# A change to a kernel

A Trainium2 kernel in raw Bass. Each change is traced through the code before it is run; then its result is given, and at the end why.

## The inputs

From the reference program:

~~~python
D_MODEL = 1024
BATCH = 1
SEQ = 512
DEPTH = 1
DEC_BATCH = 1
DEC_SEQ = 32
PAST_LEN = 256
CHUNK = 64
REC_BLOCK = CHUNK // 4
HG_HEADS = 4
HG_DK = 128
HG_DV = 128
GDN_HEADS = 4
GDN_DK = 128
GDN_DV = 128
CONV_W = 4
D_FF = -(-(8 * D_MODEL) // (3 * 256)) * 256
N_MOD = 6
EPS = 1e-6
HG_QK = HG_HEADS * HG_DK
HG_V = HG_HEADS * HG_DV
GDN_QK = GDN_HEADS * GDN_DK
GDN_V = GDN_HEADS * GDN_DV
CONV_CH = 2 * GDN_QK + GDN_V
IN_SIZES = (HG_QK, HG_QK, HG_V, HG_V, GDN_QK, GDN_QK, GDN_V, GDN_HEADS, GDN_HEADS, GDN_V, D_MODEL, D_MODEL)
D_IN = 2 * HG_QK + 2 * HG_V + 2 * GDN_QK + 2 * GDN_V + 2 * GDN_HEADS + 2 * D_MODEL
kernel_name = "hybrid_hgrn2_gdn_streaming_step"
_drawn_inputs = setup_inputs
def setup_inputs(seed: int = 0) -> dict:
    key = jax.random.key(seed)
    ks = jax.random.split(key, 24)
    nrm = lambda k, shape, scale: jax.random.normal(k, shape, jnp.float32) * scale
    dt = jnp.exp(jax.random.uniform(ks[15], (DEPTH, GDN_HEADS), jnp.float32, math.log(1e-3), math.log(1e-1)))
    return {
        "x_prompt": nrm(ks[0], (BATCH, SEQ, D_MODEL), 1.0),
        "x_sample": nrm(ks[1], (DEC_BATCH, DEC_SEQ, D_MODEL), 1.0),
        "state_hgrn": nrm(ks[2], (DEPTH, DEC_BATCH, HG_HEADS, HG_DK, HG_DV), 0.5),
        "state_gdn": nrm(ks[3], (DEPTH, DEC_BATCH, GDN_HEADS, GDN_DK, GDN_DV), 0.1),
        "state_conv": nrm(ks[4], (DEPTH, DEC_BATCH, CONV_W - 1, CONV_CH), 1.0),
        "c_prompt": nrm(ks[5], (BATCH, D_MODEL), 1.0),
        "c_sample": nrm(ks[6], (DEC_BATCH, D_MODEL), 1.0),
        "w_ada": nrm(ks[7], (DEPTH, D_MODEL, N_MOD * D_MODEL), 0.5 * D_MODEL ** -0.5),
        "b_ada": nrm(ks[8], (DEPTH, N_MOD * D_MODEL), 0.02),
        "norm_mix": 1.0 + nrm(ks[9], (DEPTH, D_MODEL), 0.02),
        "w_in": nrm(ks[10], (DEPTH, D_MODEL, D_IN), D_MODEL ** -0.5),
        "hg_lb": nrm(ks[11], (DEPTH, HG_QK), 1.0),
        "hg_norm": 1.0 + nrm(ks[12], (DEPTH, HG_DV), 0.02),
        "conv_w": nrm(ks[13], (DEPTH, CONV_W, CONV_CH), CONV_W ** -0.5),
        "gdn_a_log": jnp.log(jax.random.uniform(ks[14], (DEPTH, GDN_HEADS), jnp.float32, 1.0, 16.0)),
        "gdn_dt_bias": dt + jnp.log(-jnp.expm1(-dt)),
        "gdn_norm": 1.0 + nrm(ks[16], (DEPTH, GDN_DV), 0.02),
        "w_proj_a": nrm(ks[17], (DEPTH, HG_V, D_MODEL), HG_V ** -0.5),
        "w_proj_b": nrm(ks[18], (DEPTH, GDN_V, D_MODEL), GDN_V ** -0.5),
        "w_out": nrm(ks[19], (DEPTH, D_MODEL, D_MODEL), D_MODEL ** -0.5),
        "norm_ffn": 1.0 + nrm(ks[20], (DEPTH, D_MODEL), 0.02),
        "w_up": nrm(ks[21], (DEPTH, D_MODEL, 2 * D_FF), D_MODEL ** -0.5),
        "w_down": nrm(ks[22], (DEPTH, D_FF, D_MODEL), D_FF ** -0.5),
        "final_norm": 1.0 + nrm(ks[23], (D_MODEL,), 0.02),
    }
def setup_inputs(seed=0):
    import zlib
    import numpy as np
    out = dict(_drawn_inputs(seed))
    spreads = {}
    factors = {'state_hgrn': 4.965, 'hg_norm': 8.0, 'gdn_norm': 8.0, 'norm_ffn': 8.0, 'final_norm': 2.903}
    for name, (base, spread) in spreads.items():
        noise = np.random.default_rng([zlib.crc32(name.encode()), seed]).standard_normal(out[name].shape)
        drawn = base * np.exp(spread * noise) if base else spread * noise
        out[name] = jnp.asarray(drawn.astype(out[name].dtype))
    for name, factor in factors.items():
        out[name] = (out[name] * factor).astype(out[name].dtype)
    return out
~~~

## The kernel

This version passes the check below. Parts that the changes do not touch are left out, as marked.

~~~python
from contextlib import ExitStack
import numpy as np
import concourse.bass as bass
from concourse import mybir
F32 = mybir.dt.float32
F32R = mybir.dt.float32r
U32 = mybir.dt.uint32
ALU = mybir.AluOpType
ACT = mybir.ActivationFunctionType
P = 128
D = 1024
KD = D // P
SEQ, DEC = 512, 32
TOK = SEQ + DEC
HALF = TOK // 2
NH = 4
CONV_W = 4
D_FF = 2816
KF = D_FF // P
QUAD = 32
# ... lines 21 to 23 left out
N_CHUNK = SEQ // P
CHUNKS = N_CHUNK + 1
FILLS = [(0, 1), (2, 3), (4,)]
QSCALE = float(P) ** -0.5
EARLY = 4
THIRDS = [range(0, 3), range(3, 6), range(6, KD)]
# ... lines 30 to 45 stand in the diff
BETWEEN = [
    (('g_x', 0, 0), 1), (('g_y', 0, 2), 1), (('g_y', 0, 4), 4), (('g_y', 0, 6), 2), (('g_u', 0, 0), 3),
# ... lines 48 to 67 left out
ROW = TOK + 8
# ... lines 69 to 76 left out
    def __init__(self, w, nk, src, k0, group, first, last, m=P, cols=None):
        self.w, self.nk, self.src, self.k0, self.group = w, nk, src, k0, group
        self.first, self.last, self.m, self.cols = first, last, m, cols or m
def make_plan(t):
    jobs, groups, plan, quicks = [], [], [], []
    def tile(w, c0, m=P):
        return w[:, c0:c0 + m].rearrange("(k p) m -> p k m", p=P)
    def add(kind, arg, parts):
        g = len(groups)
        for n, part in enumerate(parts):
# ... lines 87 to 92 left out
        add(kind, arg, [dict(w=tile(t["w_in"], c0), nk=KD, src="h", k0=0)])
    def do(name, *arg):
        plan.append((name, *arg))
# ... lines 96 to 142 left out
        left = list(parts)
# ... lines 144 to 159 left out
        plan.extend(s for s in steps if s[0] not in ("job", "half"))
# ... lines 161 to 188 left out
    gagb = lambda: add("gagb", 0, [dict(w=t["w_in"][:, 3584:3584 + 2 * NH].rearrange("(k p) m -> p k m", p=P),
                                         nk=KD, src="h", k0=0, m=QUAD + NH, cols=2 * NH)])
# ... lines 191 to 250 left out
    for k, m, inside, after in (("b", EARLY - 1, O_ORDER[0:1], O_ORDER[1:3]), ("a", EARLY, O_ORDER[3:4], O_ORDER[4:6]),
                                ("b", EARLY, O_ORDER[6:7], O_ORDER[7:8])):
# ... lines 253 to 266 left out
    for m in range(KD):
        add("out", m, [dict(w=tile(t["w_out"], m * P), nk=KD, src="y", k0=0)])
    plan.insert(len(plan) - 1, ("split", len(jobs) + 1))
# ... lines 270 to 275 stand in the diff
        for c0 in (0, D_FF):
# ... lines 277 to 285 stand in the diff
            nxt = u + 1 if u < us[-1] else None
            for p in range(len(PRODUCTS)):
                do("q_mul", u, p)
            if u > us[0]:
                do("q_a", u - 1, 0)
                do("q_hi", u, "d")
# ... lines 292 to 322 left out
            if nxt is not None:
                do("q_hi", nxt, 3)
                do("q_lo", nxt, 3)
            do("q_silu", u, 0)
        do("q_a", us[-1], 0)
        do("q_ahi", us[-1])
        do("q_alo", us[-1])
# ... lines 330 to 352 stand in the diff
        add("down", m, [dict(w=t["w_down"][k0 * P:(k0 + nk) * P, m * P:(m + 1) * P].rearrange("(k p) m -> p k m", p=P),
                             nk=nk, src="a", k0=k0) for k0, nk in ((PART, KD), (PART + KD, KF - PART - KD))])
# ... lines 355 to 360 left out
        plan.extend(s for s in steps if s[0] == "job")
# ... lines 362 to 371 left out
        while plan[at][0] not in stops:
# ... lines 373 to 393 left out
        if plan[n][0] in ("g_norm", "onorm"):
# ... lines 395 to 406 left out
    for before, count in BETWEEN:
        at = next(i for i, x in enumerate(plan) if key(x) == before)
# ... lines 409 to 430 left out
def build(nc, t, outs):
    jobs, groups, plan, quicks = make_plan(t)
# ... lines 433 to 441 left out
    for kind, _, _ in groups:
# ... lines 443 to 445 left out
    split = [i for i in range(len(jobs)) if i not in quick_at]
# ... lines 447 to 451 left out
    ending = len(groups) - 1
# ... lines 453 to 460 left out
    order = [nth(n) for n in range(len(plan))]
# ... lines 462 to 466 left out
    with ctx:
        def sb(name, shape, dt=F32):
            return ctx.enter_context(nc.sbuf_tensor(name, shape, dt))
        def sem(name):
            return ctx.enter_context(nc.semaphore(name))
# ... lines 472 to 479 left out
        mod = sb("mod", [P, 6 * KD, 2])
        gain = sb("gain", [P, 2, KD])
# ... lines 482 to 488 left out
        h_hi = sb("h_hi", [P, KD, ROW], F32R)
        h_lo = sb("h_lo", [P, KD, ROW], F32R)
# ... lines 491 to 495 left out
        val = sb("val", [P, 2, TOK])
        base = (nc.sbuf_base + 31) // 32 * 32
        room = 229344 - base
        where = dict(rec=base, mix=base, ffn=base)
        def at(phase, name, shape, dt=F32, off=None):
            if off is None:
                off = where[phase]
                where[phase] = off + (int(np.prod(shape[1:])) * 4 + 31) // 32 * 32
                assert where[phase] <= base + room, (phase, name, where[phase] - base, room)
            return nc.alloc_sbuf_tensor_at(name, shape, dt, offset=off)
        row, tile = TOK * 4, CHUNKS * 2 * P * 4
        xT = at("rec", "xT", [P, KD, TOK])
# ... lines 508 to 580 left out
        where["mix"] += 2 * KD * row
        o_hi = at("mix", "o_hi", [P, 2 * NH, TOK], F32R)
        o_lo = at("mix", "o_lo", [P, 2 * NH, TOK], F32R)
        gate = at("mix", "gate", [P, 2, TOK])
        ya = at("mix", "ya", [P, 2, TOK])
# ... lines 586 to 591 stand in the diff
        x7_lo = at("ffn", "x7_lo", [P, 7, KP, HALF], F32R)
        x7 = at("ffn", "x7", [P, 7, KP, HALF], off=x7_at + 7 * KP * HALF * 4)
        ytok = at("ffn", "ytok", [P, CHUNKS, D], off=x7_at)
        sum_hi = at("ffn", "sum_hi", [P, 4, KP, P], F32R)
        sum_lo = at("ffn", "sum_lo", [P, 4, KP, P], F32R)
# ... lines 597 to 603 left out
        b12 = at("ffn", "b12", [P, KP, HALF], off=near + 2 * 2 * row)
        w_aside["ffn"] = (at("ffn", "up0_hi", [P, KD, P], F32R, off=near + 3 * 2 * row),
                          at("ffn", "up0_lo", [P, KD, P], F32R, off=near + 3 * 2 * row + KD * P * 4))
        ff_shift = at("ffn", "ff_shift", [P, 2, 2, 2])
        g_act = sq
        partial = nc.alloc_sbuf_tensor_at("partial", [P, 4, HALF], F32, offset=rn_at)
        def a_tile(m):
            j = m if m < PART else m - PART
            return a_near[:, j, :, :] if j < 5 else a_far[:, j - 5, :, :]
# ... lines 613 to 616 left out
        src = dict(h=(h_hi, h_lo), o=(o_hi, o_lo), y=(y_hi, y_lo), h2=(h_hi, h_lo))
# ... lines 618 to 628 left out
        G = ctx.enter_context(nc.psum_tensor("G", [P, 2, 2, 512], F32))
# ... lines 630 to 658 left out
        silu_done = sem("silu_done")
        rn_ready = sem("rn_ready")
        rn_used = sem("rn_used")
        val_ready = sem("val_ready")
        hi_ready = sem("hi_ready")
        lo_ready = sem("lo_ready")
# ... lines 665 to 693 left out
        x_scaled = sem("x_scaled")
        x_shifted = sem("x_shifted")
        x_summed = sem("x_summed")
        x7_hi_done = sem("x7_hi_done")
        x7_lo_done = sem("x7_lo_done")
        sum_ready = dict(pool=sem("sum_ready_pool"), dve=sem("sum_ready_dve"))
        q_hi_done = sem("q_hi_done")
        q_lo_done = sem("q_lo_done")
        q_done = sem("q_done")
        q_kept = sem("q_kept")
        q_out = sem("q_out")
# ... lines 705 to 718 left out
        def bc(ap, n):
            return ap.unsqueeze(len(ap.shape)).broadcast_to([*ap.shape, n])
# ... lines 721 to 727 stand in the diff
            who, k = freed[n]
            eng.wait_ge(bank_user[who], k)
        def wait_slot(eng, g):
            who, k = slot_freed[g]
            eng.wait_ge(slot_user[who], k)
# ... lines 733 to 738 left out
        GROUPS = [slice(0, SEQ), slice(SEQ, TOK)]
# ... lines 740 to 748 left out
        def spot(*step):
            return plan.index(step)
# ... lines 751 to 767 left out
        groups_at = {(kind, arg): g for g, (kind, arg, _) in enumerate(groups)}
# ... lines 769 to 776 left out
            return pair if name[0] == "g" else 2 + pair
        run_first = {}
# ... lines 779 to 798 stand in the diff
            eng.wait_ge(sum_ready[who], len(own) * u + own.index(what) + 1)
        def sum_of(u, what):
# ... lines 801 to 803 left out
        def a_no(u):
            return 4 * KD + quicks[u][1]
# ... lines 806 to 809 left out
        def _(sp):
# ... lines 811 to 814 left out
            def load(i):
                if i - RAW in quick_at:
                    u, h = quick_at[i - RAW]
                    sp.wait_ge(q_lo_done, 6 * u + 5 + h)
# ... lines 819 to 849 left out
        for i, job in enumerate(jobs):
# ... lines 851 to 935 left out
        def _(act):
            steps = [0]
            pend = []
            seen = dict(conv=0, og=0, val=0)
# ... lines 940 to 948 left out
            def split_weights(i):
# ... lines 950 to 959 left out
                    act.wait_ge(job_done, i - 2)
                elif nth_ring[i] >= 2:
# ... lines 962 to 972 stand in the diff
                dst = pend.pop()
                act.wait_ge(cy_ready, seen["conv"])
                loaded[0] = "silu"
                act.activation(dst[:, 0:SEQ], cy[:, 0:SEQ], ACT.Silu)
                act.activation(dst[:, SEQ:TOK], cy[:, SMP:SMP + DEC], ACT.Silu).then_inc(conv_ready, 1)
            def rnorm(n, count):
                q, bank = norms[n], first_fill[n]
                dst = rn[:, q % 2, :]
                ln_exp_tables()
                if q >= 2:
                    act.wait_ge(rn_used, q - 1)
                for k, cols_ in enumerate(GROUPS):
                    act.wait_ge(fill_done, bank + k + 1)
                    act.activation(dst[:, cols_], R[:, (bank + k) % 4, 0:cols_.stop - cols_.start], ACT.Ln,
                                   bias=eps[:, 0:1], scale=1.0 / count).then_inc(bank_user["act"], 1)
                wait_bank(act, bank + 1)
                act.activation(dst, dst, ACT.Exp, scale=-0.5).then_inc(rn_ready, 1)
            def read_banks(n, k0, pieces, func=ACT.Copy, scale=1.0):
                for k, (dst, view) in enumerate(pieces):
                    act.wait_ge(fill_done, first_fill[n] + k0 + k + 1)
# ... lines 993 to 1006 left out
            for n, step in enumerate(plan):
                name, a = step[0], step[1:]
# ... lines 1009 to 1028 stand in the diff
                    hi = quick_weights(u, what)[0]
                    if what == "g":
                        wait_weights(act, i)
                        act.wait_ge(job_done, ring[nth_ring[i] - 2] + 1)
                        act.activation(hi, raw[:, i % RAW, :, :], ACT.Copy).then_inc(q_hi_done, 1)
                    elif what == "d":
# ... lines 1035 to 1037 left out
                        act.activation(hi, raw_block(u, 2, 2), ACT.Copy).then_inc(q_hi_done, 1)
                    else:
                        wait_sum(act, u, what)
                        act.activation(hi, w_sum[:, what - 1, :, :], ACT.Copy).then_inc(q_hi_done, 1)
                elif name == "q_read":
                    u, r = a
                    act.wait_ge(q_done, 7 * u + READS[r] + 1)
# ... lines 1045 to 1051 stand in the diff
                    act.wait_ge(q_out, 3 * u + (3, 1)[h])
                    loaded[0] = "silu"
                    x = q_halves(g_act[:, u % 2, :])[h]
                    act.activation(x, x, ACT.Silu).then_inc(q_silu_done, 1)
                elif name == "q_ahi":
                    v = a_no(a[0])
                    act.wait_ge(val_ready, v + 1)
                    act.activation(a_tile(quicks[a[0]][1])[:, 0, :], val[:, v % 2, :], ACT.Copy).then_inc(hi_ready, 1)
# ... lines 1060 to 1104 left out
                elif name == "h1":
                    act.wait_ge(gain_ready, a[0] + 1)
                    for k in (2 * a[0], 2 * a[0] + 1):
                        seen["val"] += 1
                        for g, cols_ in enumerate(GROUPS):
                            ins = act.activation(h_hi[:, k, cols_], xT[:, k, cols_], ACT.Identity,
                                                 bias=mod[:, k, g:g + 1], scale=gain[:, g, k:k + 1])
# ... lines 1112 to 1180 left out
                elif name == "tail":
# ... lines 1182 to 1194 left out
                    cols_ = slice((KD - 1) * P, D)
# ... lines 1196 to 1210 left out
                elif name == "evac":
                    g = a[0]
                    kind, arg, _ = groups[g]
# ... lines 1214 to 1240 left out
                    elif kind in ("hi", "hq"):
                        pair, h = arg
                        wait_group(act, g)
                        dst = inp[:, pair, h, :]
# ... lines 1245 to 1253 left out
                    elif kind == "og":
                        if arg == NH:
                            act.wait_ge(cy_ready, 12)
                        elif arg == 0:
                            wait_bank(act, last_bank[spot("g_o", 1, 3)])
# ... lines 1259 to 1262 left out
                    elif kind == "gate":
                        k, m = (0, 1)[arg[0] == "b"], arg[1]
                        if m == 0:
                            wait_bank(act, last_bank[spot("g_o", 1, 3)])
# ... lines 1267 to 1269 left out
                        elif m > EARLY:
                            wait_slot(act, groups_at[("pa", "pb")[k], m - 1])
                        wait_group(act, g)
                        loaded[0] = "sigmoid"
                        act.activation(halves(gate_row(k, m)), slot_view(g), ACT.Sigmoid)\
                            .then_inc(slot_user["act"], 1)
                    elif kind == "pa":
                        if arg == 0:
# ... lines 1278 to 1284 stand in the diff
                        for grp, cols_ in enumerate(GROUPS):
# ... lines 1286 to 1296 stand in the diff
            later = []
            seen = dict(val=0, conv=0, u=0, s=0)
# ... lines 1299 to 1304 left out
            def split_weights(i):
                job = jobs[i]
                dve.wait_ge(w_hi_done, nth_split[i] + 1)
                if i == gab:
                    hi, lo = weights(i)
                    for q in range(2):
                        at_ = slice(q * QUAD, q * QUAD + NH)
                        ins = dve.tensor_tensor(lo[:, :, at_], raw[:, i % RAW, :, q * NH:(q + 1) * NH],
                                                hi[:, :, at_].bitcast(F32), ALU.subtract)
                    ins.then_inc(w_lo_done, 1)
                    return
                hi, lo = (w[:, 0:job.nk, 0:job.m] for w in weights(i))
                dve.tensor_tensor(lo, raw[:, i % RAW, 0:job.nk, 0:job.m], hi.bitcast(F32),
# ... lines 1318 to 1340 stand in the diff
            def bank(n, k):
                dve.wait_ge(fill_done, first_fill[n] + k + 1)
                return (first_fill[n] + k) % 4
            def copy_packed(n, dst, mask, lv):
# ... lines 1345 to 1366 left out
            for n, step in enumerate(plan):
                name, a = step[0], step[1:]
                if name in ("job", "duo", "split_next"):
                    if a[-1] == out0:
                        low_parts()
                    if follows.get(a[-1]) not in (None, *early) and (name == "split_next" or a[-1] not in woven):
# ... lines 1373 to 1401 stand in the diff
                    u, what = a
                    i = quicks[u][0]
# ... lines 1404 to 1409 left out
                    dve.tensor_tensor(w_sum[:, what - 1, :, :], *sum_of(u, what), ALU.add).then_inc(sum_ready["dve"], 1)
                elif name == "q_lo":
# ... lines 1412 to 1418 stand in the diff
                    dve.tensor_tensor(lo, x, hi.bitcast(F32), ALU.subtract).then_inc(q_lo_done, 1)
                elif name == "q_c12":
                    u = a[0]
                    low_parts()
                    dve.wait_ge(q_done, 7 * u + 4)
                    dve.wait_ge(q_kept, 4 * u + 3)
                    dve.tensor_tensor(q_halves(g_act[:, u % 2, :])[1], q_bank(u, "y"), partial[:, 2, :], ALU.add)\
                        .then_inc(q_out, 1)
                elif name == "q_c22":
                    u = a[0]
                    dve.wait_ge(q_kept, 4 * u + 4)
                    dve.tensor_tensor(q_halves(val[:, a_no(u) % 2, :])[1], partial[:, 3, :], partial[:, 1, :], ALU.add)\
                        .then_inc(q_out, 1)
                elif name == "q_c11":
                    u = a[0]
                    dve.wait_ge(q_done, 7 * u + 6)
                    dve.tensor_tensor(q_halves(g_act[:, u % 2, :])[0], q_bank(u, "z"), partial[:, 0, :], ALU.add)\
                        .then_inc(q_out, 1)
                elif name == "q_a":
# ... lines 1438 to 1440 left out
                    if h:
                        dve.wait_ge(q_out, 3 * u + 2)
# ... lines 1443 to 1446 left out
                elif name == "q_alo":
                    v = a_no(a[0])
                    hi, lo = (a_tile(quicks[a[0]][1])[:, part, :] for part in range(2))
# ... lines 1450 to 1497 left out
                elif name == "ada_part":
                    u, g = a
                    half = u // ADA_TILES
# ... lines 1501 to 1662 left out
                elif name in ("g_o", "h_o"):
# ... lines 1664 to 1674 left out
                    for h in range(2):
# ... lines 1676 to 1678 left out
                        else:
                            last = (c + 1) * P - 1 if c < N_CHUNK else TOK - 1
# ... lines 1681 to 1715 left out
                elif name == "o_sq":
                    hd = a[0]
                    wait_bank(dve, last_bank[spot("h_o" if hd < NH else "g_o", hd % NH // 2, 3)])
# ... lines 1719 to 1724 left out
                elif name == "ogate":
# ... lines 1726 to 1730 left out
                    wait_slot(dve, groups_at["og", hd])
                    dve.tensor_tensor(x, o[:, hd, :], og_row(hd), ALU.mult).then_inc(val_ready, 1)
                    low_parts(1)
                elif name == "last":
                    if a[0] == 0:
                        dve.wait_ge(half_done, 1)
                    else:
                        wait_group(dve, ending)
                    whole, spans = LAST[a[0]]
# ... lines 1740 to 1746 stand in the diff
                    dve.tensor_tensor(sq[:, 0, span], xT[:, m, span], xT[:, m, span], ALU.mult).then_inc(acc_ready, 1)
                    if a[0] == 0:
                        dve.wait_ge(fill_done, last_bank[spot("y_t", m - 2)] + 1)
                    dve.tensor_scalar(val[:, m % 2, span], xT[:, m, span],
                                      vT[:, NA + VB["final"] + m:NA + VB["final"] + m + 1], None,
                                      ALU.mult).then_inc(yT_ready, 1)
                elif name == "tail":
                    dve.wait_ge(tok_rn, a[0] + 1)
                    wait_bank(dve, last_bank[spot("y_t", KD - 2)])
                    for c in TAIL[a[0]][::2]:
                        L = length(c)
                        dve.tensor_scalar(ytok[0:L, c, 0:D - P], ytok[0:L, c, 0:D - P], rn_tok[0:L, 2 * c:2 * c + 1], None,
                                          ALU.mult).then_inc(y_scaled["dve"], 1)
# ... lines 1760 to 1766 stand in the diff
                        dve.wait_ge(sp_log, 1)
                        dve.tensor_scalar(vec4[:, 3:4], vec4[:, 2:3], -1.0, None, ALU.mult)
                        ga = acc[0:NH, :]
                        dve.tensor_scalar(rows[:, 0, :], ga, vec4[:, 0:1], 0.0, ALU.add, ALU.max)
                        link(dve.tensor_scalar(rows[:, 1, :], ga, vec4[:, 0:1], None, ALU.add))
                        dve.scalar_tensor_tensor(rows[:, 1, :], rows[:, 0, :], -2.0, rows[:, 1, :], ALU.mult,
                                                 ALU.add).then_inc(x_rows, 1)
                    elif kind in ("pa", "pb"):
                        wait_group(dve, g)
                        k = 0 if kind == "pa" else 1
                        wait_slot(dve, groups_at["gate", ("ab"[k], arg)])
# ... lines 1778 to 1782 left out
                        if kind == "pa":
                            x = new_val(y_hi[:, arg, :], y_lo[:, arg, :])
                            dve.tensor_tensor(x, ya[:, 0, :], ya[:, 1, :], ALU.add).then_inc(val_ready, 1)
                    elif g != ending and kind in ("out", "down", "down_a"):
# ... lines 1787 to 1790 left out
                        for grp, half, inside, cols_ in PIECES:
                            ins = dve.scalar_tensor_tensor(xT[:, arg, cols_], G[:, s, half, inside],
                                                           mod[:, v * KD + arg, grp:grp + 1], xT[:, arg, cols_],
                                                           ALU.mult, ALU.add)
# ... lines 1795 to 1801 stand in the diff
                            ins.then_inc(val_ready, 1)
                        if kind != "down_a":
                            add_square(arg, 1 if kind == "out" else 2)
                        if kind == "out" and arg == KD - 1:
                            low_parts()
                        if kind == "down":
                            if arg >= 2:
                                dve.wait_ge(fill_done, last_bank[spot("y_t", arg - 2)] + 1)
# ... lines 1810 to 1812 left out
                    elif kind == "ffg":
                        if arg == 0:
                            mean_rn = rnorm(spot("sums"))
                        wait_group(dve, g)
                        dve.tensor_tensor(halves(g_act[:, arg % 2, :]), slot_view(g), halves(mean_rn), ALU.mult)
# ... lines 1818 to 1832 stand in the diff
            def fill(n, k, products):
                f = first_fill[n] + k
# ... lines 1835 to 1839 left out
            def products(*parts, ks=None):
                for k in range(jobs[parts[0][0]].nk) if ks is None else ks:
                    for i, half in parts:
                        job = jobs[i]
# ... lines 1844 to 1850 stand in the diff
                            pe.wait_ge(lo_ready, need)
                            seen["lo"] = need
                        wh, wl = (w[:, k, 0:job.m] for w in weights(i))
                        xh, xl = moving(job, k, cols_)
# ... lines 1855 to 1875 left out
            def wait_lv(pair, lv):
                wait_bank(pe, last_bank[spot("g_y", pair, lv)])
            pe.wait_ge(ident_in, 16)
            for n, step in enumerate(plan):
                name, a = step[0], step[1:]
                if name == "job":
                    i = a[0]
                    job = jobs[i]
# ... lines 1884 to 1896 stand in the diff
                    else:
                        products((a[0], 1), ks=THIRDS[0] if a[0] in woven else None)
                elif name == "more":
                    products((a[0], a[1]), ks=THIRDS[a[2]])
                elif name == "q_mul":
                    u, p = a
                    first = run_first[u]
                    what, b = PRODUCTS[p]
                    bank = "xyxyxzx"[p]
                    if p == 0:
                        if u < first + 2:
                            wait_slot(pe, groups_before[first] - 2 + u - first)
                        else:
                            pe.wait_ge(val_ready, a_no(u - 2) + 1)
                    elif p == 1 and u > first:
                        pe.wait_ge(q_out, 3 * (u - 1) + 1)
                    elif p == 5:
                        if u == first:
                            wait_slot(pe, groups_before[first] - 1)
                        else:
# ... lines 1917 to 1925 stand in the diff
                    out = q_bank(u, bank)
                    for k in range(KP):
                        wh, wl = hi[:, k, :], lo[:, k, :]
# ... lines 1929 to 1940 left out
                elif name == "first_chunks":
                    wait_slot(pe, jobs[a[0]].group - 2)
# ... lines 1943 to 2169 left out
    low = np.stack([m[0:QUAD, 0:QUAD].T for m in levels[:LAST_SMALL + 1]], 1)
    low = np.tile(low, (P // QUAD, 1, 1)).astype(np.float32)
# ... lines 2172 to 2177 left out
    row = lambda *names: np.concatenate([x[n].reshape(-1, P) for n in names])
# ... lines 2179 to 2208 left out
~~~

## The check

Each version is built for the chip and then run in the instruction-level simulator with its race detector on. The run must end, and the outputs must be finite and agree with the reference within bounds. A version can fail by a data race, a semaphore race, a deadlock, NaN or inf, wrong values, a read of memory that it has not written, or a refusal by the build. The simulator fills memory that was never written with NaN and refuses most reads of bytes that still belong to an earlier tile.

## Change 1, to the kernel above

~~~diff
--- before.py
+++ after.py
@@ -30,16 +30,22 @@
 PACK = 2 * N_CHUNK
 LAST_SMALL = 4
 STAGES = 4
-PLAIN = 4
+PLAIN = 5
 PART = 10
 KP = KD // 2
 SUM_BY = {1: "pool", 2: "dve", 4: "dve", 3: "pool"}
 SUM_ORDER = (1, 2, 4, 3)
-PRODUCTS = (("g", 0), (1, 1), (2, 2), (4, 3), (3, 4), ("g", 5), ("d", 6))
 SUM_USED = {1: 2, 2: 3, 4: 4, 3: 5}
 READS = (0, 1, 2, 4)
 PREPARED = ("g", 1, 2, 4, 3, "d")
-B11, NT1, NT2, B22, T3, B21, T4 = range(7)
+FIRST_HI = (1, 2, "g", 4, 3, "d")
+FIRST_LO = (1, "g", 2, 4, 3, "d")
+T4, B11, NT1, NT2, B22, T3, B21 = range(7)
+B12 = 7
+NORMED = (B11, B12, B22, B21)
+SUMMED = (NT1, NT2, T3, T4)
+ROUNDED = (B11, NT1, B22, NT2, T3, B21, T4)
+PRODUCTS = (("g", B11), (1, NT1), (2, NT2), (4, B22), (3, T3), ("g", B21), ("d", T4))
 SUMS_AT = 4
 ADA_TILES = 4 * KD
 HK = D // 2
@@ -270,6 +276,7 @@
     def up(m):
         add("ffg", m, [dict(w=tile(t["w_up"], m * P), nk=KD, src="h2", k0=0)])
         add("ffu", m, [dict(w=tile(t["w_up"], D_FF + m * P), nk=KD, src="h2", k0=0)])
+        do("up_mul", m)
     def quick(m):
         u = len(quicks)
         quicks.append((len(jobs), m))
@@ -277,9 +284,9 @@
             jobs.append(Job(tile(t["w_up"], c0 + m * P), KD, "x7", 0, None, True, True))
         return u
     def prepare(u):
-        return [("q_add", u, 1), ("q_add", u, 2), ("q_hi", u, "g"), ("q_hi", u, 1), ("q_lo", u, "g"), ("q_hi", u, 2),
-                ("q_lo", u, 1), ("q_add", u, 4), ("q_hi", u, 4), ("q_lo", u, 2), ("q_add", u, 3), ("q_lo", u, 4),
-                ("q_hi", u, 3), ("q_lo", u, 3), ("q_hi", u, "d"), ("q_lo", u, "d")]
+        return [("q_add", u, 1), ("q_add", u, 2), ("q_hi", u, 1), ("q_lo", u, 1), ("q_hi", u, 2), ("q_add", u, 4)], \
+               [("q_hi", u, "g"), ("q_lo", u, "g"), ("q_lo", u, 2), ("q_hi", u, 4), ("q_add", u, 3)], \
+               [("q_lo", u, 4), ("q_hi", u, 3), ("q_lo", u, 3), ("q_hi", u, "d"), ("q_lo", u, "d")]
     def quick_run(ms):
         us = [quick(m) for m in ms]
         for u in us:
@@ -330,23 +337,39 @@
     def behind_step(step, *steps):
         at = plan.index(step) + 1
         plan[at:at] = steps
+    u0 = len(jobs)
     for n in range(2):
-        do("first_chunks", len(jobs) + n)
+        do("first_chunks", u0 + n)
+    do("split", u0 + 2)
     do("sums")
-    u0 = len(jobs)
+    for b in NORMED[:3]:
+        do("x_norm", b)
+    do("x_shift", B11)
     duo(lambda: up(0))
     for m in range(1, PLAIN):
         up(m)
-    behind_step(("duo", u0, u0 + 1), *[("x_norm", k) for k in (0, 2, 4, 6, 1, 3, 5, 7)])
-    behind_step(("half", u0 + 2), *[("x_sum", j) for j in (NT1, NT2, T3, T4)])
-    for i, blocks in ((3, (B11, NT1)), (4, (NT2,)), (5, (B22, T3)), (6, (B21, T4))):
-        behind_step(("half", u0 + i), *[(x, b) for b in blocks for x in ("x_hi", "x_lo")])
-    behind_step(("half", u0 + 7), *prepare(0))
+    first, last = u0 + 2, u0 + 2 * PLAIN - 1
+    later_mul = ("up_mul", 0)
+    plan.remove(later_mul)
+    behind_step(("duo", u0, u0 + 1), ("split_hi", first + 1))
+    behind_step(("half", first), ("split_lo", first + 1), ("x_norm", B21), ("x_shift", B12), later_mul)
+    behind_step(("half", first + 1), ("x_sum", NT1), ("x_hi", B11), ("x_shift", B22), ("x_lo", B11))
+    behind_step(("half", first + 2), ("x_sum", NT2), ("x_shift", B21), ("x_hi", NT1))
+    behind_step(("half", first + 3), ("x_sum", T3), ("x_lo", NT1), ("x_hi", B22), ("x_sum", T4), ("x_hi", NT2))
+    behind_step(("half", first + 4), ("x_lo", B22), ("x_hi", T3))
+    behind_step(("half", first + 5), ("x_lo", NT2), ("x_hi", B21), ("x_lo", T3))
+    behind_step(("half", first + 6), ("x_hi", T4), ("x_lo", B21))
+    sums, high, low = prepare(0)
+    behind_step(("half", last), ("x_lo", T4), *sums, *high)
+    plan.extend(low)
     quick_run(range(PLAIN, PART))
     for m in range(KD):
         add("down_a", m, [dict(w=t["w_down"][k0 * P:(k0 + nk) * P, m * P:(m + 1) * P].rearrange("(k p) m -> p k m", p=P),
-                               nk=nk, src="a", k0=k0) for k0, nk in ((0, PART - KD), (PART - KD, KD))])
-    behind_step(("half", len(jobs) - 2), *prepare(len(quicks)))
+                               nk=nk, src="a", k0=k0) for k0, nk in ((0, PART // 2), (PART // 2, PART // 2))])
+    sums, high, low = prepare(len(quicks))
+    behind_step(("half", len(jobs) - 2), *sums)
+    behind_step(("half", len(jobs) - 1), *high)
+    plan.extend(low)
     quick_run(range(PART, KF))
     for m in range(KD):
         mark = len(plan)
@@ -586,6 +609,7 @@
         assert where["mix"] == base + 36 * row
         y_hi = at("mix", "y_hi", [P, KD, TOK], F32R)
         y_lo = at("mix", "y_lo", [P, KD, TOK], F32R, off=base + KD * row)
+        xg = at("ffn", "xg", [P, KD, TOK], off=base + 2 * KD * row)
         where["ffn"] += KD * row
         x7_at = where["ffn"]
         x7_hi = at("ffn", "x7_hi", [P, 7, KP, HALF], F32R)
@@ -721,7 +745,7 @@
         def mid(ap, n):
             return ap.unsqueeze(1).broadcast_to([ap.shape[0], n, ap.shape[1]])
         def slot_view(g):
-            return G[:, g % 2, :, 0:HALF]
+            return G[:, slot_of(g), :, 0:HALF]
         def halves(ap):
             return ap.rearrange("p (n t) -> p n t", n=2)
         def wait_bank(eng, n):
@@ -779,20 +803,22 @@
         for u, (i, m) in enumerate(quicks):
             run_first[u] = u if not u or quicks[u - 1][0] + 2 != i else run_first[u - 1]
         groups_before = {u: sum(x[0] == "evac" for x in plan[:plan.index(("q_mul", u, 0))]) for u in run_first.values()}
-        run_ends = {groups_before[f]: max(u for u in run_first if run_first[u] == f) for f in groups_before}
+        run_last = {f: max(u for u in run_first if run_first[u] == f) for f in groups_before}
+        def slot_of(g):
+            return (g + sum(groups_before[f] <= g and (run_last[f] - f + 1) % 2 for f in groups_before)) % 2
+        def run_before(g):
+            return next((f for f in groups_before if g - groups_before[f] in (0, 1)), None)
         def q_bank(u, which):
             first = run_first[u]
-            s = groups_before[first] % 2
+            s = slot_of(groups_before[first] - 2)
             if which == "x":
                 return G[:, (s + u - first) % 2, 0, 0:HALF]
             return G[:, s if which == "y" else 1 - s, 1, 0:HALF]
         def raw_block(u, i, j):
             at_ = (quicks[u][0] + i - 1) % RAW
             return raw[:, at_, j - 1:KD:2, :]
-        def x_places(k):
-            if k % 2:
-                return x7[:, B21, k // 2, :], x7[:, B22, k // 2, :]
-            return x7[:, B11, k // 2, :], b12[:, k // 2, :]
+        def x_block(b):
+            return b12[:, :, :] if b == B12 else x7[:, b, :, :]
         def wait_sum(eng, u, what):
             who = SUM_BY[what]
             own = [s for s in SUM_ORDER if SUM_BY[s] == who]
@@ -962,11 +988,11 @@
                     act.wait_ge(job_done, ring[nth_ring[i] - 2] + 1)
                 act.activation(weights(i)[0][:, 0:job.nk, 0:job.m], raw[:, i % RAW, 0:job.nk, 0:job.m],
                                ACT.Copy).then_inc(w_hi_done, 1)
-            def split_val(dst):
+            def split_val(dst, src=None):
                 v = seen["val"]
                 seen["val"] += 1
                 act.wait_ge(val_ready, v + 1)
-                act.activation(dst, val[:, v % 2, :], ACT.Copy).then_inc(hi_ready, 1)
+                act.activation(dst, val[:, v % 2, :] if src is None else src, ACT.Copy).then_inc(hi_ready, 1)
             def conv_silu():
                 if not pend:
                     return
@@ -1009,20 +1035,27 @@
                 if name in ("job", "duo", "split_next"):
                     if follows.get(a[-1]) not in (None, *early) and (name == "split_next" or a[-1] not in woven):
                         split_weights(follows[a[-1]])
-                elif name == "x_norm":
-                    k = a[0]
-                    act.wait_ge(x_scaled, order[n] + 1)
-                    left, right = x_places(k)
-                    for dst, g in ((left, 0), (right[:, 0:SEQ - HALF], 0), (right[:, SEQ - HALF:HALF], 1)):
-                        ins = act.activation(dst, dst, ACT.Identity, bias=mod[:, 3 * KD + k, g:g + 1])
+                elif name == "x_shift":
+                    b = a[0]
+                    act.wait_ge(x_scaled, NORMED.index(b) + 1)
+                    x = x_block(b)
+                    for j in range(KP):
+                        k = 2 * j + (b in (B21, B22))
+                        for g, cols_ in ((0, slice(0, SEQ - HALF)), (1, slice(SEQ - HALF, HALF))) \
+                                if b in (B12, B22) else ((0, slice(0, HALF)),):
+                            ins = act.activation(x[:, j, cols_], x[:, j, cols_], ACT.Identity, bias=mod[:, 3 * KD + k, g:g + 1])
                     ins.then_inc(x_shifted, 1)
                 elif name == "x_hi":
                     b = a[0]
-                    if b in (NT1, NT2, T3, T4):
-                        act.wait_ge(x_summed, (NT1, NT2, T3, T4).index(b) + 1)
+                    if b in SUMMED:
+                        act.wait_ge(x_summed, SUMMED.index(b) + 1)
                     else:
-                        act.wait_ge(x_shifted, KD)
+                        act.wait_ge(x_shifted, NORMED.index(b) + 1)
+                    if b not in (T4, B11, NT1, NT2):
+                        act.wait_ge(x_scaled, len(NORMED))
                     act.activation(x7_hi[:, b, :, :], x7[:, b, :, :], ACT.Copy).then_inc(x7_hi_done, 1)
+                elif name == "up_mul":
+                    split_val(a_tile(a[0])[:, 0, :])
                 elif name == "q_hi":
                     u, what = a
                     i = quicks[u][0]
@@ -1045,7 +1078,7 @@
                     if u:
                         act.wait_ge(q_out, 3 * (u - 1) + (3, 2, 1, 2)[r])
                     else:
-                        act.wait_ge(val_ready, a_no(0))
+                        wait_slot(act, groups_before[0] - 1)
                     act.activation(partial[:, r, :], q_bank(u, "y" if r == 1 else "x"), ACT.Copy).then_inc(q_kept, 1)
                 elif name == "q_silu":
                     u, h = a
@@ -1278,7 +1311,7 @@
                             act.wait_ge(state_out, 32 * len(units))
                         split_val(y_hi[:, arg, :])
                     elif kind == "out":
-                        split_val(h_hi[:, arg, 0:TOK])
+                        split_val(h_hi[:, arg, 0:TOK], xg[:, arg, :])
                     elif kind == "ffg":
                         wait_slot(act, g)
                         loaded[0] = "silu"
@@ -1286,11 +1319,6 @@
                             x = g_act[:, arg % 2, cols_]
                             ins = act.activation(x, x, ACT.Silu, bias=ff_shift[:, 0, arg % 2, grp:grp + 1])
                         ins.then_inc(silu_done, 1)
-                    elif kind == "ffu":
-                        v = seen["val"]
-                        seen["val"] += 1
-                        act.wait_ge(val_ready, v + 1)
-                        act.activation(a_tile(arg)[:, 0, :], val[:, v % 2, :], ACT.Copy).then_inc(hi_ready, 1)
         @block.vector
         def _(dve):
             steps = [0]
@@ -1318,23 +1346,23 @@
                                   ALU.subtract).then_inc(w_lo_done, 1)
             def low_parts(keep=0):
                 while len(later) > keep:
-                    v, hi, lo, shift = later.pop(0)
+                    v, hi, lo, shift, x = later.pop(0)
                     dve.wait_ge(hi_ready, v + 1)
                     if shift is None:
-                        ins = dve.tensor_tensor(lo, val[:, v % 2, :], hi.bitcast(F32), ALU.subtract)
+                        ins = dve.tensor_tensor(lo, x, hi.bitcast(F32), ALU.subtract)
                     else:
                         for g, cols_ in enumerate(GROUPS):
                             ins = dve.scalar_tensor_tensor(lo[:, cols_], val[:, v % 2, cols_], shift[:, g:g + 1],
                                                            hi[:, cols_].bitcast(F32), ALU.add, ALU.subtract)
                     ins.then_inc(lo_ready, 1)
-            def new_val(hi, lo, shift=None):
+            def new_val(hi, lo, shift=None, x=None):
                 v = seen["val"]
                 seen["val"] += 1
                 low_parts(1)
                 if v >= 2:
                     dve.wait_ge(lo_ready, v - 1)
-                later.append((v, hi, lo, shift))
-                return val[:, v % 2, :]
+                later.append((v, hi, lo, shift, val[:, v % 2, :] if x is None else x))
+                return later[-1][-1]
             def rnorm(n):
                 dve.wait_ge(rn_ready, norms[n] + 1)
                 return rn[:, norms[n] % 2, :]
@@ -1373,29 +1401,23 @@
                         split_weights(follows[a[-1]])
                     low_parts()
                 elif name == "x_norm":
-                    k = a[0]
-                    mean_rn = rnorm(spot("sums"))
-                    left, right = x_places(k)
-                    for dst, g, cols_ in ((left, 0, slice(0, HALF)), (right[:, 0:SEQ - HALF], 0, slice(HALF, SEQ)),
-                                          (right[:, SEQ - HALF:HALF], 1, slice(SEQ, TOK))):
-                        ins = dve.scalar_tensor_tensor(dst, xT[:, k, cols_], gain[:, g, k:k + 1], mean_rn[:, cols_],
-                                                       ALU.mult, ALU.mult)
-                    ins.then_inc(x_scaled, 1)
+                    b = a[0]
+                    cols_ = slice(HALF, TOK) if b in (B12, B22) else slice(0, HALF)
+                    dve.tensor_tensor(x_block(b), xg[:, int(b in (B21, B22)):KD:2, cols_],
+                                      mid(rnorm(spot("sums"))[:, cols_], KP), ALU.mult).then_inc(x_scaled, 1)
                 elif name == "x_sum":
                     j = a[0]
-                    dve.wait_ge(x_shifted, KP if j == NT1 else KD)
-                    if j == NT1:
-                        ins = dve.tensor_tensor(x7[:, j, :, :], x7[:, B11, :, :], b12[:, :, :], ALU.subtract)
-                    elif j == T3:
-                        ins = dve.tensor_tensor(x7[:, j, :, :], x7[:, B22, :, :], b12[:, :, :], ALU.subtract)
+                    dve.wait_ge(x_shifted, (2, 3, 3, 4)[SUMMED.index(j)])
+                    if j in (NT1, T3):
+                        ins = dve.tensor_tensor(x_block(j), x_block(B11 if j == NT1 else B22), x_block(B12), ALU.subtract)
                     else:
                         dve.wait_ge(x_summed, 1 if j == NT2 else 2)
-                        ins = dve.scalar_tensor_tensor(x7[:, j, :, :], x7[:, NT1 if j == NT2 else NT2, :, :], -1.0,
-                                                       x7[:, B22 if j == NT2 else B21, :, :], ALU.mult, ALU.subtract)
+                        ins = dve.scalar_tensor_tensor(x_block(j), x_block(NT1 if j == NT2 else NT2), -1.0,
+                                                       x_block(B22 if j == NT2 else B21), ALU.mult, ALU.subtract)
                     ins.then_inc(x_summed, 1)
                 elif name == "x_lo":
                     b = a[0]
-                    dve.wait_ge(x7_hi_done, b + 1)
+                    dve.wait_ge(x7_hi_done, ROUNDED.index(b) + 1)
                     dve.tensor_tensor(x7_lo[:, b, :, :], x7[:, b, :, :], x7_hi[:, b, :, :].bitcast(F32), ALU.subtract)\
                         .then_inc(x7_lo_done, 1)
                 elif name == "q_add" and SUM_BY[a[1]] == "dve":
@@ -1412,7 +1434,7 @@
                     u, what = a
                     i = quicks[u][0]
                     hi, lo = quick_weights(u, what)
-                    dve.wait_ge(q_hi_done, 6 * u + PREPARED.index(what) + 1)
+                    dve.wait_ge(q_hi_done, 6 * u + (FIRST_HI if run_first[u] == u else PREPARED).index(what) + 1)
                     if what in (1, 2):
                         wait_sum(dve, u, 2 * what)
                     x = raw[:, i % RAW, :, :] if what == "g" else raw_block(u, 2, 2) if what == "d" else w_sum[:, what - 1, :, :]
@@ -1740,7 +1762,7 @@
                     m = KD - 1
                     for grp, span in enumerate(spans):
                         start = span.start - whole.start
-                        ins = dve.scalar_tensor_tensor(xT[:, m, span], G[:, ending % 2, a[0], start:start + span.stop - span.start],
+                        ins = dve.scalar_tensor_tensor(xT[:, m, span], G[:, slot_of(ending), a[0], start:start + span.stop - span.start],
                                                        mod[:, 5 * KD + m, grp:grp + 1], xT[:, m, span], ALU.mult, ALU.add)
                     link(ins)
                     span = whole
@@ -1760,7 +1782,7 @@
                 elif name == "evac":
                     g = a[0]
                     kind, arg, _ = groups[g]
-                    s = g % 2
+                    s = slot_of(g)
                     done = slot_user["dve"]
                     if kind == "gagb":
                         wait_slot(dve, g)
@@ -1795,7 +1817,7 @@
                         ins.then_inc(done, 1)
                         wait_slot(dve, g)
                         if kind == "out":
-                            x = new_val(h_hi[:, arg, 0:TOK], h_lo[:, arg, 0:TOK])
+                            x = new_val(h_hi[:, arg, 0:TOK], h_lo[:, arg, 0:TOK], x=xg[:, arg, :])
                             for grp, cols_ in enumerate(GROUPS):
                                 ins = dve.tensor_scalar(x[:, cols_], xT[:, arg, cols_], gain[:, grp, arg:arg + 1], None,
                                                         ALU.mult)
@@ -1818,15 +1840,23 @@
                         dve.tensor_copy(ff_shift[:, 0, arg % 2, :], G[:, s, 1, HALF:HALF + 2]).then_inc(done, 1)
                     elif kind == "ffu":
                         wait_group(dve, g)
-                        x = new_val(*(a_tile(arg)[:, part, :] for part in range(2)))
-                        dve.tensor_tensor(halves(x), slot_view(g), halves(mean_rn), ALU.mult)
+                        v = seen["val"]
+                        seen["val"] += 1
+                        low_parts()
+                        dve.wait_ge(lo_ready, v - 1)
+                        dve.tensor_tensor(halves(val[:, v % 2, :]), slot_view(g), halves(mean_rn), ALU.mult)
                         dve.tensor_copy(ff_shift[:, 1, arg % 2, :], G[:, s, 1, HALF:HALF + 2]).then_inc(done, 1)
-                        wait_slot(dve, g)
-                        dve.wait_ge(silu_done, arg + 1)
-                        for grp, cols_ in enumerate(GROUPS):
-                            ins = dve.scalar_tensor_tensor(x[:, cols_], x[:, cols_], ff_shift[:, 1, arg % 2, grp:grp + 1],
-                                                           g_act[:, arg % 2, cols_], ALU.add, ALU.mult)
-                        ins.then_inc(val_ready, 1)
+                elif name == "up_mul":
+                    m = a[0]
+                    v = seen["val"] - 1
+                    x = val[:, v % 2, :]
+                    wait_slot(dve, groups_at["ffu", m])
+                    dve.wait_ge(silu_done, m + 1)
+                    for grp, cols_ in enumerate(GROUPS):
+                        ins = dve.scalar_tensor_tensor(x[:, cols_], x[:, cols_], ff_shift[:, 1, m % 2, grp:grp + 1],
+                                                       g_act[:, m % 2, cols_], ALU.add, ALU.mult)
+                    ins.then_inc(val_ready, 1)
+                    later.append((v, *(a_tile(m)[:, part, :] for part in range(2)), None, x))
         @block.tensor
         def _(pe):
             seen = dict(s=0, lo=0)
@@ -1844,7 +1874,7 @@
                         cols_ = slice(HALF, TOK + 2 if job.src == "h2" else TOK) if half else slice(0, HALF)
                         if job.group == ending:
                             cols_ = LAST[half][0]
-                        out = G[0:job.m, job.group % 2, half, 0:cols_.stop - cols_.start]
+                        out = G[0:job.m, slot_of(job.group), half, 0:cols_.stop - cols_.start]
                         at = job.k0 + k
                         need = vals_before[job.src] + (O_ORDER.index(at) if job.src == "o" else at) + 1
                         if need > seen["lo"]:
@@ -1884,13 +1914,19 @@
                     g = job.group
                     if job.first and g >= 2:
                         wait_slot(pe, g - 2)
-                        if g in run_ends:
-                            pe.wait_ge(q_out, 3 * run_ends[g] + 1)
-                        elif g - 1 in run_ends:
-                            pe.wait_ge(val_ready, a_no(run_ends[g - 1]) + 1)
+                        first = run_before(g)
+                        if first is not None:
+                            u = run_last[first]
+                            same = (slot_of(groups_before[first] - 2) + u - first) % 2 == slot_of(g)
+                            pe.wait_ge(val_ready, a_no(u if same else u - 1) + 1)
                     pe.wait_ge(w_lo_done, nth_split[i] + 1)
                     products((i, 0), ks=range(KD - 1) if i == out0 else THIRDS[0] if i in woven else None)
                 elif name == "half":
+                    g = jobs[a[0]].group
+                    if jobs[a[0]].first and run_before(g) is not None:
+                        first = run_before(g)
+                        same = slot_of(groups_before[first] - 2) == slot_of(g)
+                        pe.wait_ge(q_out, 3 * run_last[first] + (1 if same else 3))
                     if a[0] == out0:
                         products((a[0], 1), ks=range(KD - 1))
                         products((a[0], 0), (a[0], 1), ks=(KD - 1,))
@@ -1917,9 +1953,9 @@
                             pe.wait_ge(q_out, 3 * u)
                     if p in (2, 3, 4, 6):
                         pe.wait_ge(q_kept, 4 * u + {2: 1, 3: 2, 4: 3, 6: 4}[p])
-                    pe.wait_ge(q_lo_done, 6 * u + PREPARED.index(what) + 1)
+                    pe.wait_ge(q_lo_done, 6 * u + (FIRST_LO if first == u else PREPARED).index(what) + 1)
                     if u == 0:
-                        pe.wait_ge(x7_lo_done, b + 1)
+                        pe.wait_ge(x7_lo_done, ROUNDED.index(b) + 1)
                     hi, lo = quick_weights(u, what)
                     if what == "g":
                         hi, lo = (w[:, p // 5:KD:2, :] for w in (hi, lo))
~~~

### Trace

1. Hunks in order.
 - Constants: PLAIN goes 4 to 5, the block numbers become T4=0 … B21=6 and B12=7, and order tuples are added.
 - Plan: `up_mul` is added. `prepare` returns three lists. `x_norm`, `x_shift`, `x_sum`, `x_hi` and `x_lo` are re-interleaved, and `split`, `split_hi`, `split_lo` steps are placed. `down_a` is cut 5+5.
 - Buffers: `xg` sits at `base + 2*KD*row`, and `slot_view` goes through `slot_of`.
 - Helpers: `run_last`, `slot_of`, `run_before` and `x_block` replace `run_ends` and `x_places`.
 - ACT: `x_shift`, the `x_hi` waits, `up_mul`, the `q_read` wait, and the split of `out` read from `xg`.
 - DVE: `low_parts`/`new_val` carry x, and per-block `x_norm`, `x_sum`, `x_lo`, `q_lo`, `ffu` and `up_mul` change.
 - PE: slots, the waits after a run, and the `q_mul` waits.

2. Placement of `xg`. One row is 544*4 = 2176 bytes. `y_lo` is at rows 8..16, and `assert where["mix"] == base + 36 * row` after o_hi, o_lo (8 rows each), gate and ya (2 each) puts `o_hi` at rows 16..24. `xg` takes those rows. Is `o_hi` still read? The first write follows `wait_group` of out 0, whose contraction needs all eight y tiles; the PE issues the pa/pb products earlier and completes matmuls in program order, as the Trainium skill states for TensorE. The o reads are finished by then.

3. `xg` against x7. The printed `where["ffn"] += KD * row` suggests x7_at at row 8. Each block is 4*272*4 = 4352 bytes, two rows. x7_hi blocks 0..3 then take rows 8..16, blocks 4..6 rows 16..22, and x7 starts at row 22, so x7[T4] is at 22..24. Could x_hi of B22 (block 4) erase `xg` early? `if b not in (T4, B11, NT1, NT2): act.wait_ge(x_scaled, len(NORMED))` covers exactly blocks 4..6. The T4 sum waits x_shifted 4, which follows x_scaled 4. Under that layout both overlaps are ordered.

4. Counts for the blocks. `x_norm` runs B11, B12, B22 before the duo and B21 behind half(first): NORMED order, x_scaled 1..4. `x_shift` runs B11, B12, B22, B21: same order. Sums run NT1, NT2, T3, T4 with x_shifted 2, 3, 3, 4. NT1 needs B11 and B12 (2), NT2 needs B22 (3), T3 needs B22 and B12 (3), T4 needs B21 (4). `x_hi` appears as B11, NT1, B22, NT2, T3, B21, T4, equal to ROUNDED, and `x_lo` does the same. The PE's `ROUNDED.index(b) + 1` matches.

5. x7 starts 7*KP*HALF*4 past x7_hi, which is where x7_lo lies, so `x_lo` overwrites x7[b]. Does a sum read after that? B11: NT1 sum, then x_lo B11. NT1: NT2 sum behind first+2, x_lo behind first+3. B22: T3 sum behind first+3, x_lo behind first+4. NT2 and B21: T4 sum behind first+3, x_lo behind first+5 and first+6. All are on one engine, with the reads first in program order.

6. Shapes. `x_block(b)` is [128,4,272]; `xg[:, 0:8:2, cols_]` and the broadcast rn row match. The shift splits B12 and B22 at SEQ-HALF = 240, which is token 512. Odd k belongs to B21 and B22, as before. The gain is already in `xg`, so values keep their meaning.

7. b12 is at near + 4 rows, which is a_tile(2). ACT writes that tile at up_mul 2 after val_ready, incremented by DVE's up_mul 2. That comes after the T3 sum (behind half(first+3), before up_mul 2), the last b12 reader. Ordered.

8. `up_mul`. For m=0, v=32 at the ffu evacuation, and `v = seen["val"] - 1` gives 32 at the moved step, provided evac ffu 0 stands among the duo's retained steps (its adder is left out). The next ffu flushes with `low_parts()` and waits lo_ready v-1, so val[v%2] of v-2 is free. ACT's up_mul m-1 precedes that flush in the plan, so no cycle. The same-engine read of val and ff_shift is closed by `wait_slot(dve, groups_at["ffu", m])`. g_act of m=4 (buffer 0) is next written by q_c12 of u=0, behind its `low_parts()`, which waits hi_ready for that value.

9. `partial` was guarded by val_ready for u=0, because it lies at `rn_at`, probably over rn. The new guard is `wait_slot(act, groups_before[0] - 1)`. It is met by the tensor_copy after the last ffu's multiply by mean_rn; VectorE is strict FIFO, and x_norm is earlier still. The removed wait is covered.

10. Slots. Run 0 has 5 tiles (u 0..4), run 1 has 12 (u 5..16). Let G0 = groups_before[0], s = G0%2. Group G0 gets slot 1-s. Its half 0 was x of u=3: `same` is false and the PE waits a_no(3)+1. Its half 1 was z: q_out 3*4+3, c11. Group G0+1 gets slot s: x of u=4, a_no(4)+1; half 1 was y, q_out 13, c12. Run 1: groups_before = G0+8, s = slot_of(G0+6), first group slot s, last x at 1-s: waits a_no(15)+1, half 1 waits q_out 49. All read-before-write pairs are covered. `slot_of(ending)` agrees in PE and DVE.

11. `prepare`: hi runs 1, 2, g, 4, 3, d = FIRST_HI; lo runs 1, g, 2, 4, 3, d = FIRST_LO. Sum order remains 1, 2, 4, 3. lo 1 follows add 2; lo 2 follows add 4, matching `wait_sum(dve, u, 2 * what)`. The SP's 6u+5 still follows both uses of g.

12. Could `split` u0+2 ahead of the sums deadlock? The duo's printed inputs need nothing that ACT does after that split, and one of up0's two jobs has weight buffers of its own. The handlers of `split`, `split_hi`, `split_lo` and the set `early` are in left-out lines; whether `early` takes in u0+3 cannot be read. No finding rests on that.

13. `down_a` with nk=5: printed slices use `job.nk`, so the second job needs tiles 5..9, and q_alo of u=4 is issued before. Nothing open there.

14. Weighing: no fault follows from the printed lines. The riskiest new access is x7_hi over `xg`, closed by the x_scaled wait in `x_hi`; the remaining doubt is the unseen split handling. The forecast is a pass.

Verdict before the run: it passes the check (chance of passing: 77 in 100).

### Result

The version passed the check. It also gave the right result on a Trainium2 chip.

## Why change 1 passed

A near version read memory that it had not written, or went out of bounds:

~~~text
RuntimeError: Attempt to read data for psum tensor G (id: 1) accessed memory that's partially uninitialized
~~~

From that version to this one:

~~~diff
--- before.py
+++ after.py
@@ -1763,5 +1763,5 @@
                     for grp, span in enumerate(spans):
                         start = span.start - whole.start
-                        ins = dve.scalar_tensor_tensor(xT[:, m, span], G[:, ending % 2, a[0], start:start + span.stop - span.start],
+                        ins = dve.scalar_tensor_tensor(xT[:, m, span], G[:, slot_of(ending), a[0], start:start + span.stop - span.start],
                                                        mod[:, 5 * KD + m, grp:grp + 1], xT[:, m, span], ALU.mult, ALU.add)
                     link(ins)
~~~

With this change a PSUM slot is no longer plain group parity. The x bank, which takes four of the seven products of a tile, alternates between the two slots by tile, and the first run now has five tiles, an odd count, so `slot_of` adds one to every group from that run onward. The second run has 12 tiles and adds nothing. For the last group `slot_of(ending)` is therefore the opposite of `ending % 2`.

The most fragile place is a reader that spells its own index, the `last` step. The PE writes `out = G[0:job.m, slot_of(job.group), half, ...]` with `cols_ = LAST[half][0]`. The read `G[:, slot_of(ending), a[0], ...]` follows it into the same slot, and `wait_group(dve, ending)` or `half_done` orders the two.

The near version kept `ending % 2` there and nothing else differs. Its read goes to the other slot, which belongs to the group before. The message says that a read of `G` met memory that is partially uninitialized. Likely the read reaches columns which the 272- or 274-column halves of other groups never filled; the spans of `LAST` are not printed. The deciding rule is in the code: writer and reader of a group must reach the same slot. The failure with only this line different confirms the mismatch.

The trace in hindsight. The forecast was right. Step 10 decided it: it recounted the slots after the five-tile and 12-tile runs and ended with "`slot_of(ending)` agrees in PE and DVE", the very line that the near version lacks. It did not work out that this slot is opposite to `ending % 2`. Recounted, the waits q_out 15, 13 and 49 and the x tiles u=3, 4, 15 and 16 are correct. Step 2's `wait_group` for out 0, step 8's place of evac ffu 0 and step 12's split handlers rested on left-out lines. The pass in the simulator and the right result on the chip show that none of these doubts broke this run.

To carry over. When a change replaces a plain parity by a function for PSUM slots, check that every reader and writer of the buffer uses the function, special last-group steps included. Compute both formulas for the last group to see whether a leftover parity would differ.
